# A change to a kernel

A Trainium2 kernel in Tile. Each change is traced through the code before it is run; then its result is given, and at the end why.

## The reference

~~~python
import numpy as np
def setup_inputs():
    B, H, S = (2, 8, 2112)
    max_rel = 16
    return {'logits': np.random.randn(B, H, S, S).astype(np.float32), 'rel_bias': np.random.randn(H, 2 * max_rel + 1).astype(np.float32)}
def reference(logits, rel_bias):
    B, H, S, _ = logits.shape
    max_rel = 16
    pos = np.arange(S)
    rel = pos[:, None] - pos[None, :]
    rel_clipped = np.clip(rel, -max_rel, max_rel) + max_rel
    bias = rel_bias[:, rel_clipped].copy()
    logits = logits + bias[None, :, :, :]
    logits = logits - logits.max(axis=-1, keepdims=True)
    exp = np.exp(logits)
    return (exp / exp.sum(axis=-1, keepdims=True)).astype(np.float32)
import numpy as _np_drawn
_drawn = setup_inputs
def setup_inputs():
    _np_drawn.random.seed(92544728)
    return _drawn()
~~~

## The kernel

This version passes the check below.

~~~python
from contextlib import ExitStack
import concourse.bass as bass
import concourse.tile as tile
from concourse import bass_utils, mybir
from concourse._compat import with_exitstack
FP32 = mybir.dt.float32
INT32 = mybir.dt.int32
EXP = mybir.ActivationFunctionType.Exp
ALU = mybir.AluOpType
@with_exitstack
def kernel_body(
    ctx: ExitStack,
    tc: tile.TileContext,
    logits: bass.AP,
    rel_bias: bass.AP,
    out: bass.AP,
):
    nc = tc.nc
    P = 128
    B, H, S, S2 = logits.shape
    assert S == S2
    MR = 16
    W = 2 * MR + 1
    Q = P // (B * H)
    T = S // Q
    assert Q * B * H == P and T * Q == S and T % W == 0
    M = T // W
    R = 4
    PARTS = [(0, 2), (2, R)]
    BUFS = 6
    N = T // R
    assert N * R == T and N % BUFS == 0
    FW = S + T - 1
    NB = (FW - 2 * MR) // W
    assert NB * W + 2 * MR == FW
    RS = R * S
    const = ctx.enter_context(tc.tile_pool(name="const", bufs=1))
    F = const.tile([P, FW], FP32, tag="F", name="F")
    rbP = const.tile([P, W], FP32, tag="rbP", name="rbP")
    one = const.tile([P, 1], FP32, tag="one", name="one")
    L = [const.tile([P, RS], FP32, tag=f"L{u}", name=f"L{u}") for u in range(BUFS)]
    tot = [const.tile([P, R], FP32, tag=f"tot{u}", name=f"tot{u}") for u in range(BUFS)]
    qi, mm, qm, eq, lt, gt, rest = (
        L[BUFS - 1][:, NB * m : NB * (m + 1)] for m in range(7)
    )
    qi = qi.bitcast(INT32)
    mm = mm.bitcast(INT32)
    def rows(t, start, run=RS):
        return bass.AP(
            tensor=t.tensor, offset=t.offset + start * S, ap=[[T * S, P], [1, run]]
        )
    section = ctx.enter_context(tc.tile_critical(name="rows"))
    loaded = [nc.alloc_semaphore(f"loaded{u}") for u in range(BUFS)]
    stored = [nc.alloc_semaphore(f"stored{u}") for u in range(BUFS)]
    table = nc.alloc_semaphore("table")
    blocks_ready = nc.alloc_semaphore("blocks_ready")
    strip = nc.alloc_semaphore("strip")
    first = nc.alloc_semaphore("first")
    made = nc.alloc_semaphore("made")
    added = nc.alloc_semaphore("added")
    summed = nc.alloc_semaphore("summed")
    inverted = nc.alloc_semaphore("inverted")
    scaled = nc.alloc_semaphore("scaled")
    def take(eng, sem, v):
        eng.wait_ge(sem, v).then_inc(sem, -v)
    def load(eng, u, start):
        eng.dma_start(out=L[u][:], in_=rows(logits, start)).then_inc(loaded[u], 16)
    def store(eng, u, start):
        take(eng, scaled, 1)
        eng.dma_start(out=rows(out, start), in_=L[u][:]).then_inc(stored[u], 16)
    def reload(eng, u, start):
        take(eng, stored[u], 16)
        load(eng, u, start)
    def add(eng, u, r0, r1, start):
        x = L[u]
        x3 = bass.AP(
            tensor=x.tensor,
            offset=x.offset + (r1 - 1) * S,
            ap=[[list(x.ap[0])[0], P], [-S, r1 - r0], [1, S]],
        )
        F3 = bass.AP(
            tensor=F.tensor,
            offset=(F.offset + T - r1) - start,
            ap=[[list(F.ap[0])[0], P], [1, r1 - r0], [1, S]],
        )
        eng.tensor_tensor(out=x3, in0=x3, in1=F3, op=ALU.add).then_inc(added, 1)
    def exps(eng, u):
        for r0, r1 in PARTS:
            take(eng, added, 1)
            for i in range(r0, r1):
                x = L[u][:, i * S : (i + 1) * S]
                e = eng.activation(out=x, in_=x, func=EXP, accum_out=tot[u][:, i : i + 1])
            e.then_inc(summed, 1)
    def vec(eng, u, start, loads):
        eng.wait_ge(loaded[u], loads)
        for r0, r1 in PARTS:
            add(eng, u, r0, r1, start)
        for r0, r1 in PARTS:
            take(eng, summed, 1)
            t = tot[u][:, r0:r1]
            eng.reciprocal(out=t, in_=t).then_inc(inverted, 1)
            take(eng, inverted, 1)
            for i in range(r0, r1):
                x = L[u][:, i * S : (i + 1) * S]
                e = eng.tensor_scalar_mul(out=x, in0=x, scalar1=tot[u][:, i : i + 1])
        e.then_inc(scaled, 1)
    def passes(eng, n0, body):
        with eng.Fori(0, ((N - n0) // BUFS - 1) * 8 + 1, 8) as i:
            for n in range(n0, n0 + BUFS):
                body(n % BUFS, i * (BUFS * R // 8) + n * R, i * 2 + 16 * (n // BUFS + 1))
    def strip_of(eng):
        assert M * Q & (M * Q - 1) == 0
        low = rbP[:, W - 1 : W]
        high = rbP[:, 0:1]
        pitch = list(F.ap[0])[0]
        blocks = bass.AP(tensor=F.tensor, offset=F.offset + MR, ap=[[pitch, P], [W, NB], [1, W]])
        rev = bass.AP(
            tensor=rbP.tensor,
            offset=rbP.offset + W - 1,
            ap=[[list(rbP.ap[0])[0], P], [0, NB], [-1, W]],
        )
        def wide(t):
            return bass.AP(
                tensor=t.tensor, offset=t.offset, ap=[[list(t.ap[0])[0], P], [1, NB], [0, W]]
            )
        def step(ins):
            ins.then_inc(strip, 1)
            take(eng, strip, 1)
        take(eng, blocks_ready, 2)
        step(eng.tensor_single_scalar(out=qi, in_=qi, scalar=M * Q - 1, op=ALU.bitwise_and))
        step(eng.tensor_tensor(out=qm, in0=qi, in1=mm, op=ALU.subtract))
        for m, op in ((eq, ALU.is_equal), (lt, ALU.is_gt), (gt, ALU.is_lt)):
            step(eng.tensor_scalar(out=m, in0=qm, scalar1=0.0, scalar2=None, op0=op))
        take(eng, table, 16 * B)
        step(eng.tensor_scalar(out=rest, in0=lt, scalar1=low, scalar2=None, op0=ALU.mult))
        step(eng.tensor_copy(out=F[:, 0:MR], in_=low.to_broadcast([P, MR])))
        step(
            eng.scalar_tensor_tensor(
                out=rest, in0=gt, scalar=high, in1=rest, op0=ALU.mult, op1=ALU.add
            )
        )
        step(eng.tensor_copy(out=F[:, FW - MR : FW], in_=high.to_broadcast([P, MR])))
        step(eng.tensor_tensor(out=blocks, in0=wide(eq), in1=rev, op=ALU.mult))
        step(eng.tensor_tensor(out=blocks, in0=blocks, in1=wide(rest), op=ALU.add))
        eng.sem_inc(made, 1)
    def table_load(eng, bs):
        for b in bs:
            eng.dma_start(
                out=rbP[b * H * Q : (b + 1) * H * Q],
                in_=bass.AP(
                    tensor=rel_bias.tensor,
                    offset=rel_bias.offset,
                    ap=[[W, H], [0, Q], [1, W]],
                ),
            ).then_inc(table, 16)
    def row_load(eng, r0, m, sem):
        x = L[0]
        eng.dma_start(
            out=bass.AP(
                tensor=x.tensor,
                offset=x.offset + r0 * S,
                ap=[[list(x.ap[0])[0], P], [2 * S, m], [1, S]],
            ),
            in_=bass.AP(
                tensor=logits.tensor,
                offset=logits.offset + r0 * S,
                ap=[[T * S, P], [2 * S, m], [1, S]],
            ),
        ).then_inc(sem, 16)
    with nc.Block() as block:
        @block.sync
        def _(eng):
            row_load(eng, 0, 2, first)
            if R > 3:
                row_load(eng, 1, (R - 2) // 2, first)
            eng.wait_ge(loaded[BUFS - 2], 16)
            passes(eng, 0, lambda u, start, loads: store(eng, u, start))
            for n in range(BUFS):
                take(eng, stored[n], 16)
        @block.gpsimd
        def _(eng):
            row_load(eng, R - 1 if R > 3 else 1, 1, loaded[0])
            eng.iota(qi, pattern=[[0, NB]], base=0, channel_multiplier=M).then_inc(
                blocks_ready, 1
            )
            eng.iota(mm, pattern=[[1, NB]], base=1 - M, channel_multiplier=0).then_inc(
                blocks_ready, 1
            )
            for n in range(1, BUFS):
                if n == BUFS - 1:
                    take(eng, made, 1)
                load(eng, n, n * R)
            passes(eng, BUFS, lambda u, start, loads: reload(eng, u, start))
        @block.scalar
        def _(eng):
            table_load(eng, range(B))
            eng.activation(
                out=one, in_=nc.const_aps.tensor(0.0, [P, 1], FP32), func=EXP
            )
            passes(eng, 0, lambda u, start, loads: exps(eng, u))
        @block.vector
        def _(eng):
            strip_of(eng)
            take(eng, first, 16 * (R - 2))
            passes(eng, 0, lambda u, start, loads: vec(eng, u, start, loads))
_INS = ['logits', 'rel_bias']
_OUTS = [((2, 8, 2112, 2112), 'float32')]
def kernel(**inputs):
    import numpy as _np
    import concourse.bacc as _bacc
    import concourse.tile as _tile
    from concourse import mybir as _mybir
    from concourse.bass_utils import run_bass_kernel_spmd as _run
    nc = _bacc.Bacc("TRN2", target_bir_lowering=False, num_devices=1)
    arrays, args = {}, []
    for name in _INS:
        a = _np.ascontiguousarray(inputs[name])
        if a.dtype.kind in "iu":
            a = a.astype(_np.int64)
        arrays[f"in_{name}_dram"] = a
        args.append(nc.dram_tensor(f"in_{name}_dram", a.shape, _mybir.dt.from_np(a.dtype), kind="ExternalInput").ap())
    for i, (shape, dtype) in enumerate(_OUTS):
        dt = _mybir.dt.from_np(_np.dtype(dtype))
        args.append(nc.dram_tensor(f"out_{i}_dram", shape, dt, kind="ExternalOutput").ap())
    with _tile.TileContext(nc) as tc:
        kernel_body(tc, *args)
    r = _run(nc, [arrays], core_ids=[0])
    got = tuple(r.results[0][f"out_{i}_dram"] for i in range(len(_OUTS)))
    return got[0]
~~~

## The check

Each version is built for the chip and then run in the instruction-level simulator with its race detector on. The run must end, and the outputs must be finite and agree with the reference within bounds. A version can fail by a data race, a semaphore race, a deadlock, NaN or inf, wrong values, a read of memory that it has not written, or a refusal by the build. The simulator fills memory that was never written with NaN and refuses most reads of bytes that still belong to an earlier tile. Tile gives a tile its slot at its first write; tiles of one tag take their slots in the order in which the code first writes them, while other ready work may be reordered; a deadlock over slots is found when the kernel is built. The race detector takes semaphore waits and drains, with what follows from them, as order. Queue order serves between TensorE's matmuls and transposes, except in the row-tile case below; on another engine it does not order a compute instruction's write after an earlier compute instruction's read, whatever the distance. It also counts as data races, when nothing orders them, two engines on one PSUM bank and 32-partition quadrant, reads included; two matmuls from different row tiles of one tiling mode into one bank and quadrant; and two Pool instructions in which different Q7 cores both read or both write the same 16 partitions, the cores being counted from each operand's start partition. A wait on an engine's compute instruction covers its earlier compute instructions. Most reads of SBUF or PSUM bytes last written under another tensor's name are refused, padding included.

## Change 1, to the kernel above

~~~diff
--- before.py
+++ after.py
@@ -25,9 +25,9 @@
     T = S // Q
     assert Q * B * H == P and T * Q == S and T % W == 0
     M = T // W
-    R = 4
-    PARTS = [(0, 2), (2, R)]
-    BUFS = 6
+    R = 6
+    PARTS = [(0, 2), (2, 4), (4, R)]
+    BUFS = 4
     N = T // R
     assert N * R == T and N % BUFS == 0
     FW = S + T - 1
~~~

### Trace

1. The diff has one hunk of three lines.
   - `R = 4` becomes `R = 6`. It touches RS, N, the `L` and `tot` shapes, `rows`, the first-trip loads of `L[0]`, and the amount taken from `first`.
   - `PARTS` gains a third pair, `[(0, 2), (2, 4), (4, R)]`. It touches the counts on `added`, `summed` and `inverted`.
   - `BUFS = 6` becomes 4. It touches the number of `L`/`tot` tiles, `loaded`/`stored`, the scratch home `L[BUFS - 1]`, and the loop steps.

2. Constants: Q = 128/16 = 8, T = 264, M = 8, W = 33. N = 264/6 = 44 with 44*6 = 264 and 44 % 4 = 0. FW = 2375 and NB = 2343/33 = 71, with 71*33 + 32 = 2375. Every assert holds.

3. Space per partition: each `L` is 6*2112*4 = 50688 bytes, and four make 202752. The old total was 6*33792 = 202752, the same. F is 9500, rbP 132, one 4, and tot 4*24 = 96. The sum is 212484 bytes against about 212992 (208 KiB). The four `tot` tiles replace six, so padding does not grow: the old tot bytes were also 96. Scratch in `L[3]` needs 7*71 = 497 of 12672 elements. Space closes.

4. Loop arithmetic: in `passes(eng, 0, ...)` the bound is (44//4 - 1)*8 + 1 = 81, so i = 0, 8, ..., 80, eleven trips. BUFS*R//8 = 3, so start moves 24 rows per trip, which is 4 buffers of 6. Trip 0 gives 0, 6, 12, 18; i = 40 gives 120 to 138; i = 80 gives 240 to 258. The last rows are 258 to 263, inside T. `loads` is 16, then 32, up to 176. For gpsimd, n0 = 4: bound 73, ten trips, starts 24 to 258. Bounds close.

5. F indices: `F.offset + T - r1 - start` with r1 = 6 and start = 258 gives 0. With r1 = 2 and start = 0 it gives 262, and the second row ends at 263 + 2111 = 2374, the last element. In bounds.

6. Counts for three parts: vector increments `added` three times per buffer and scalar takes three; `summed` and `inverted` also balance. `scaled` stays one per buffer, taken once by `store`. These balance.

7. First loads of `L[0]`. `row_load(eng, 0, 2, first)` steps 2*S twice: rows 0 and 2. `row_load(eng, 1, (R - 2) // 2, first)` has m = 2: rows 1 and 3. Gpsimd issues `row_load(eng, R - 1 ..., 1, loaded[0])`: row 5. Who writes row 4? The first `load` in gpsimd's list starts at n = 1, and `L[0]` is next loaded by `reload` after a store. Nothing loads row 4 before its first add. With R = 4 the rows were 0, 2, then 1, then 3: complete. So row 4 is an unwritten read, if the vector queue gets there.

8. Does it get there? Before its loop, vector executes `take(eng, first, 16 * (R - 2))`, now 16*4 = 64. The increments on `first` are the `.then_inc(sem, 16)` of the two sync calls: 16 + 16 = 32. With R = 4 the wait was 32, which matched. `row_load` issues one DMA whatever m is, so m = 2 adds nothing. Gpsimd's DMA goes to `loaded[0]`. No other line names `first`. The semaphore stops at 32 and the wait for 64 is never met.

9. The rest of the machine: vector ends `strip_of` normally, since `table` reaches 32, `blocks_ready` 2, and `made` is raised. Gpsimd takes `made`, loads `L[3]`, then waits in `reload` on `stored[0]` for 16. Sync passes `loaded[2]` and waits on `scaled`. Scalar waits on `added`. All three depend on vector, which stands at `first`.

10. Anything earlier? The scratch in `L[3]` is written by iota and by vector, then overwritten by the load only after `take(eng, made, 1)`. `step` waits after each vector instruction, so `made` follows the last scratch use. `row_load` into `L[0]` touches disjoint rows 0/2, 1/3 and 5. No race comes first.

11. Weighing: the missing row 4 is real, but its read lies behind the wait on `first`. The wait for 64 against 32 increments holds on every schedule and is met first. The forecast is a hang.

Verdict before the run: it deadlocks (chance of passing: 2 in 100).

### Result

The version deadlocked.

~~~text
DeadlockException: Deadlock detected!
simulate(): machine quiescent with 5 timeline(s) still parked — deadlock:
  The program has branches, so an instruction said to be still to come may never run.
  Core 0: DVE is stuck at I-195 (EventSemaphore, just after kernel.py:144): first (Sem111) is 32 and must be >= 64. Everything found on this core that adds to it has run; SP I-75 (DMACopy, kernel.py:158) is the last in program order.
  Core 0: PE is stuck at I-290 (EventSemaphore): barrier_Pool_Activation_PE_DVE_SP_release (Sem97) is 0 and must be >= 1. PL I-297 (EventSemaphore) would add 4, but comes 17 instructions after I-110, where PL is stuck; 2 more instructions would add to it.
  Core 0: PL is stuck at I-110 (EventSemaphore, just before kernel.py:67): stored0 (Sem104) is 0 and must be >= 16. SP I-83 (DMACopy, kernel.py:70) would add 16, but comes 2 instructions after I-82, where SP is stuck.
  Core 0: SP is stuck at I-82 (EventSemaphore, just before kernel.py:70): scaled (Sem116) is 0 and must be >= 1. DVE I-223 (TensorScalarPtr, kernel.py:105) would add 1, but comes 28 instructions after I-195, where DVE is stuck; 3 more instructions would add to it.
  Core 0: ACT is stuck at I-130 (EventSemaphore, just before kernel.py:92): added (Sem113) is 0 and must be >= 1. DVE I-206 (TensorTensor, kernel.py:86) would add 1, but comes 7 instructions after I-195, where DVE is stuck; 11 more instructions would add to it.
~~~

## Trying a fix

Steps 7 and 8 found both halves: DVE needs `first` at 64, while its two DMAs, I-75 the last, leave 32. A repair must count DMAs rather than rows, and load row 4; lowering the wait alone would expose that unwritten row.

~~~diff
--- before.py
+++ after.py
@@ -171,5 +171,5 @@
         @block.sync
         def _(eng):
-            row_load(eng, 0, 2, first)
+            row_load(eng, 0, (R + 1) // 2, first)
             if R > 3:
                 row_load(eng, 1, (R - 2) // 2, first)
@@ -202,5 +202,5 @@
         def _(eng):
             strip_of(eng)
-            take(eng, first, 16 * (R - 2))
+            take(eng, first, 32 if R > 3 else 16)
             passes(eng, 0, lambda u, start, loads: vec(eng, u, start, loads))
 _INS = ['logits', 'rel_bias']
~~~

The first DMA now covers rows 0, 2 and 4, the second rows 1 and 3, and Pool's row 5, so all six rows are written once. Two increments of 16 meet the wait for 32. No tile grows. The three-part handshakes run for the first time here; their counts balance and each buffer keeps its own `loaded` and `stored`, so a hidden second fault looks unlikely. Chance of passing: 93 in 100.

The patched version passed the check.

The run confirms that both hunks together close the hang and every row is loaded before use; neither hunk was tested alone, and the patched version was not run on a chip. The patch cures the fault, keeps the whole change and gives up no overlap. For an odd `R` above 3 the split would still be wrong: `(R + 1) // 2` would load the last row twice, and `(R - 2) // 2` would leave row `R - 2` without a load. At `R = 6` neither happens.

## Why change 1 failed

The deciding rule comes from the code and the message: a wait above the sum of all increments is never met. Before the change, `16 * (R - 2)` happened to equal what two DMAs add. The second fault has its own rule: a row must be loaded before its first add. A chip would hang too (not run); the Trainium skill's page on debugging hangs lists unsatisfiable semaphore waits as a cause.

The trace in hindsight. The forecast was right. Step 8 decided it, and step 9's parked places for gpsimd, sync and scalar match the message.

One literal slip, in step 8: "No other line names `first`". `first = nc.alloc_semaphore("first")` names it too, but adds nothing, so the count stands. The space sum of 212484 bytes and the loop starts up to 258 recount correctly.

Step 7's missing row 4 is also confirmed by the code, though the failing run never reached its read. The patched version loads it. The first result settles that the build accepts the sizes and that the hang comes before any reported race. The three-part handshakes and the later loop trips of steps 4 to 6 ran only in the patched version, and passed.

To carry over. When a rows-per-tile constant changes, recount each hand-split first load twice: the rows it covers, and the DMAs issued times 16 against the wait. A wait written as a formula of that constant may match the number of DMAs at one value only.
